# A change to a kernel

A Trainium2 kernel in raw Bass. Each change is traced through the code before it is run; then its result is given, and at the end why.

## The inputs

From the reference program:

~~~python
D_MODEL = 1024
BATCH = 1
SEQ = 512
DEPTH = 1
MIX_WIDTH = D_MODEL
GMLP_WIDTH = MIX_WIDTH // 2
RWKV_WIDTH = MIX_WIDTH - GMLP_WIDTH
HEAD_DIM = 64
GMLP_HEADS = GMLP_WIDTH // HEAD_DIM
RWKV_HEADS = RWKV_WIDTH // HEAD_DIM
CHUNK = 128
DECAY_LORA = 32
ICLR_LORA = 32
GATE_LORA = 96
RWKV_PROJ = 3 * RWKV_WIDTH + DECAY_LORA + ICLR_LORA + GATE_LORA
IN_WIDTH = 2 * GMLP_WIDTH + RWKV_PROJ
N_GROUPS = 4
EXPERTS_PER_GROUP = 8
N_EXPERTS = N_GROUPS * EXPERTS_PER_GROUP
TOP_K = 2
EXPERT_HIDDEN = 512
MOE_BLOCK = 128
RMS_EPS = 1e-6
LN_EPS = 1e-5
GN_EPS = 64e-5
DEPTH_2 = 2
PLE_DIM = 256
N_EVEN = (DEPTH_2 + 1) // 2
N_ODD = DEPTH_2 // 2
SSD_HEADS = 16
SSD_HEAD_DIM = 64
SSD_INNER = SSD_HEADS * SSD_HEAD_DIM
SSD_GROUPS = 2
SSD_HPG = SSD_HEADS // SSD_GROUPS
SSD_STATE = 128
SSD_CONV = 4
SSD_CHUNK = 128
SSD_XBC = SSD_INNER + 2 * SSD_GROUPS * SSD_STATE
SC_DIM = 1024
SC_CONV = 3
MIX_IN = SSD_INNER + SSD_XBC + SSD_HEADS + 3 * SC_DIM
MIX_OUT = SSD_INNER + SC_DIM
def setup_inputs(seed=0):
    out = dict(first_inputs(seed))
    for name, value in second_inputs(seed + 1).items():
        if name != "x":
            out[name + "_2"] = value
    return out
def setup_inputs(seed=0):
    import zlib
    import numpy as np
    out = dict(_drawn_inputs(seed))
    spreads = {}
    factors = {'ada_b': 4.974,
     'norm1_g': 3.462,
     'gmlp_ln_w': 7.621,
     'gmlp_ln_b': 29.05,
     'gmlp_bs': 3.46,
     'rwkv_w2': 6.962,
     'rwkv_a0': 2.727,
     'rwkv_k_k': 26.138,
     'rwkv_k_a': 5.449,
     'rwkv_gn_w': 27.071,
     'rwkv_gn_b': 46.335,
     'norm2_g': 3.524,
     'router_group_b': 8.0,
     'router_expert_b': 22.628,
     'ssd_conv_b_2': 8.0,
     'ssd_d_2': 4.399,
     'ssd_norm_w_2': 29.595,
     'b_qkv_2': 8.0,
     'attn_sinks_2': 8.0,
     'b_o_2': 5.052,
     'b_ple_gate_2': 8.0}
    for name, (base, spread) in spreads.items():
        noise = np.random.default_rng([zlib.crc32(name.encode()), seed]).standard_normal(out[name].shape)
        drawn = base * np.exp(spread * noise) if base else spread * noise
        out[name] = jnp.asarray(drawn.astype(out[name].dtype))
    for name, factor in factors.items():
        out[name] = (out[name] * factor).astype(out[name].dtype)
    return out
~~~

## The kernel

This version passes the check below. Parts that the changes do not touch are left out, as marked.

~~~python
from contextlib import ExitStack
import numpy as np
import concourse.bass as bass
from concourse import mybir
ALU = mybir.AluOpType
ACT = mybir.ActivationFunctionType
AX = mybir.AxisListType
F32 = mybir.dt.float32
I32 = mybir.dt.int32
F32R = mybir.dt.float32r
P = 128
SEQ = 512
# ... lines 13 to 17 left out
RAW = 4
RING = 8
UNIT = 2048
# ... lines 21 to 29 left out
FT = FF // P
# ... lines 31 to 83 left out
def cols(lo, hi):
    return slice(lo, hi)
# ... lines 86 to 105 left out
def dense_plan():
# ... lines 107 to 109 left out
    def mat(group, key, layer, columns, k0=0, nk=KT):
        n = len(range(*columns.indices(1 << 20))) if isinstance(columns, slice) else len(columns)
        unit(group, nk, n, lambda a: rows(a[key][layer], k0, nk, columns))
    for j in range(8):
        mat(("ada", j), "ada_w", 0, cols(256 * j, 256 * j + 256))
    for h in range(2):
        mat(("zv",), "w_in", 0, cols(512, 1024), 4 * h, 4)
    for name, lo in (("zu", 0), ("r", 1024), ("k", 1536), ("v", 2048)):
        for j in range(2):
            mat((name, j), "w_in", 0, cols(lo + 256 * j, lo + 256 * j + 256))
    mat(("lora_wa",), "w_in", 0, cols(2560, 2624))
    mat(("lora_g",), "w_in", 0, cols(2624, 2720))
    for j in range(8, 24):
        mat(("ada", j), "ada_w", 0, cols(256 * j, 256 * j + 256))
    for j in range(4):
        mat(("w_out", j), "w_out", 0, cols(256 * j, 256 * j + 256))
    n_first = len(plan)
    for j in range(8):
        mat(("sc_ch", j), "w_in_mix_2", 0,
            np.r_[3600 + P * j:3728 + P * j, 4624 + P * j:4752 + P * j])
    for j in range(4):
        mat(("sc_b", j), "w_in_mix_2", 0, cols(2576 + 256 * j, 2832 + 256 * j))
    for j in range(6):
        mat(("xbc", j), "w_in_mix_2", 0, cols(1024 + 256 * j, 1280 + 256 * j))
# ... lines 134 to 142 stand in the diff
                unit(("gu", layer, j), KT, 256, lambda a, j=j: np.concatenate(
                    [rows(a["w_ffn_gate_2"][layer], 0, 8, cols(P * j, P * j + P)),
                     rows(a["w_ffn_up_2"][layer], 0, 8, cols(P * j, P * j + P))], 2))
            for j in range(4):
                for k0, nk in HALF_UNITS[half]:
                    mat(("down", layer, half, j), "w_ffn_down_2", layer, cols(256 * j, 256 * j + 256), k0, nk)
        mat(("ple_w", layer), "w_ple_2", layer, cols(0, 1024), 0, 2)
        for j in range(4):
            mat(("ple_g", layer, j), "w_ple_gate_2", layer, cols(256 * j, 256 * j + 256))
    ffn(0)
    for j in range(4):
        mat(("q", j), "w_qkv_2", 0, Q_CHANNELS[256 * j:256 * j + 256])
    mat(("kk",), "w_qkv_2", 0, cols(1024, 1280))
    mat(("vv",), "w_qkv_2", 0, cols(1280, 1536))
    for j in range(4):
        unit(("wo", j), KT, 256, lambda a, j=j: rows(
            np.asarray(a["w_o_2"][0])[Q_CHANNELS], 0, 8, cols(256 * j, 256 * j + 256)))
    ffn(1)
    return plan, n_first
PLAN, N_FIRST = dense_plan()
MOE_UNITS = 6 * N_EXP
SPLIT_UNITS = [i for i, p in enumerate(PLAN) if p[0][0] not in ("ada",)]
SPLIT_NO = {i: n for n, i in enumerate(SPLIT_UNITS)}
UNITS_OF = {}
# ... lines 167 to 211 left out
AUX = aux_plan()
AUX_NO = {name: i for i, name in enumerate(AUX)}
# ... lines 214 to 231 left out
class Steps:
    def __init__(self, eng, sem):
        self.eng, self.sem, self.n = eng, sem, 0
    def __call__(self, ins):
        self.n += 1
        ins.then_inc(self.sem, 1)
        self.eng.wait_ge(self.sem, self.n)
def last_unit(group):
    return UNITS_OF[group][-1][0]
def build(nc, x_t, params, w_dense, p_t, w_moe, out_t, stop=None):
    ctx = ExitStack()
    with ctx:
        at_byte = [SBUF_AT]
        def sb(name, cols_):
            at = at_byte[0]
            at_byte[0] += -(-cols_ * 4 // 32) * 32
            return nc.alloc_sbuf_tensor_at(name, [P, cols_], F32, offset=at)
        sem = Named(nc, ctx)
# ... lines 250 to 259 left out
        psD = ctx.enter_context(nc.psum_tensor("psD", [P, 2, 2, 512], F32))
# ... lines 261 to 266 left out
        def pc(name, j=None, n=1):
            lo, w = PCOL[name]
# ... lines 269 to 273 left out
        X, H, YC = area(0, 8), area(4096, 8), area(8192, 8)
        XF, HF, YF = flat(0, 4096), flat(4096, 4096), flat(8192, 4096)
        o = 12288
        R, K, V, KK, A, C, E = (area(o + 2048 * i, 4) for i in range(7))
# ... lines 278 to 288 left out
        def ring_of(u, nk, nco):
            lo = (u % RAW) * UNIT
            return ring[:, lo:lo + nk * nco].rearrange("p (k n) -> p k n", k=nk)
        def bank(name):
            return psA[:, AUX_NO[name] % 4, :]
        def dbank(group):
            return psD[:, GROUP_NO[group] % 2, :, :]
        def ready(eng, name):
            eng.wait_ge(sem("aux_ready"), AUX_NO[name] + 1)
        def freed(name):
            return sem(f"aux_free{AUX_NO[name] % 4}")
        def group_ready(eng, group):
            eng.wait_ge(sem("units_done"), last_unit(("zv",) if group[0] == "zv" else group) + 1)
        def group_freed(group):
            return sem(f"pair_free{GROUP_NO[group] % 2}")
        def loaded(eng, u):
            eng.wait_ge(sem(f"ring_full{u % RAW}"), 16 * (u // RAW + 1))
        def parts_of(u, nk, nco):
            lo = 2 * (SPLIT_NO[u] % 2) * UNIT
            return [ring_r[:, lo + UNIT * i:lo + UNIT * i + nk * nco].rearrange("p (k n) -> p k n", k=nk)
                    for i in range(2)]
        def area_r(lo, tiles):
            if (lo, tiles) not in rounded:
                rounded[lo, tiles] = nc.alloc_sbuf_tensor_at(f"rounded{lo}_{tiles}", [P, tiles * SEQ], F32R,
                                                             offset=arena_at + 4 * lo)
            return rounded[lo, tiles][:, :].rearrange("p (k t) -> p k t", k=tiles)
        def parts(hi, lo, tiles):
            return area_r(hi, tiles), area_r(lo, tiles)
        class Ahead:
# ... lines 318 to 325 left out
            def leave(self, group):
                self(last_unit(("zv",) if group[0] == "zv" else group) + 2)
        def part_ready(eng, name, k):
            eng.wait_ge(sem("x_lo"), PART_NO[(name, k)] + 1)
        def part_hi_ready(eng, name, k):
            eng.wait_ge(sem("x_hi"), PART_NO[(name, k)] + 1)
# ... lines 332 to 355 left out
        at = [0]
        def take_small(n, *shape):
            lo = at[0]
# ... lines 359 to 518 left out
        def moe_act(act, step, root, ahead, x_hi):
# ... lines 520 to 528 left out
            act.activation(GE, GD, ACT.Exp).then_inc(sem("logit_exp"), 1)
            for m in range(4):
                if m == 2:
                    act.wait_ge(sem("logit_diff"), 2)
                    act.activation(E2, E2, ACT.Exp).then_inc(sem("logit_exp"), 1)
                for h in range(2):
                    n_ = ("ht", m, h)
                    ready(act, n_)
                    act.activation(HT[:, m, 512 * h:512 * h + 512], bank(n_), ACT.Copy).then_inc(freed(n_), 1)
                    act.wait_ge(freed(n_), AUX_NO[n_] // 4 + 1)
# ... lines 539 to 619 left out
        def moe_vector(dve, step, take, inv_sqrt, ahead, x_lo):
# ... lines 621 to 633 left out
            dve.nop().then_inc(freed(sb2), 1)
# ... lines 635 to 661 left out
            dve.tensor_tensor(E2, M2, M1, ALU.subtract).then_inc(sem("logit_diff"), 1)
# ... lines 663 to 720 left out
            def m_cut(E, j):
                dve.wait_ge(sem("m_hi"), E.unit(j) + 1)
                hi, lo_ = expert_parts(E.place(j, PARTS))
                dve.tensor_tensor(lo_, slot_tile(E.place(j, RAW)), hi, ALU.subtract).then_inc(sem("m_lo"), 1)
            def x_rest(E, buf):
                dve.wait_ge(sem("xe_hi"), E.e + 1)
                dve.tensor_tensor(XEP[buf][1], x_banks, XEP[buf][0], ALU.subtract).then_inc(sem("xe_lo"), 1)
            def h_rest(E):
                dve.wait_ge(sem("ht_hi"), E.e)
                dve.tensor_tensor(HTP[1][:, 0, :], h_bank, HTP[0][:, 0, :], ALU.subtract).then_inc(sem("ht_lo"), 1)
# ... lines 731 to 780 left out
            for k in range(4):
                dve.nop().then_inc(freed(("comb", k)), 1)
# ... lines 783 to 791 left out
        def moe_tensor(pe, aux, filled, dense, colsum, product, keep_clock, token_sums, spread):
# ... lines 793 to 851 left out
            for n in range(4):
                pe.wait_ge(sem(f"aux_free{n}"), (AUX_NO[("idx",)] - n) // 4 + 1)
# ... lines 854 to 957 left out
        YS2, BC = area(4096, 16), area(12288, 4)
# ... lines 959 to 962 left out
        GB = [flat(25600 + 512 * i, 512) for i in range(4)]
        CE = [flat(27648 + 512 * i, 512) for i in range(4)]
        CBM = [flat(29696 + 512 * g, 512) for g in range(2)]
        BTOK = flat(30720, 1024).rearrange("p (c g n) -> p c g n", c=4, g=2)
        XDE = flat(31744, 1024)
        ACST, DTT, DEC, DEE = (flat(32768 + 64 * i, 64) for i in range(4))
        acst, dtt, dee = (t.rearrange("p (c h) -> p c h", c=4) for t in (ACST, DTT, DEE))
        dec = DEC.rearrange("p (h c) -> p h c", h=16)
        ZT = [GB[0], GB[1], GB[2], GB[3]]
# ... lines 972 to 978 stand in the diff
        SGT = [flat(24576 + 512 * i, 512) for i in range(2)]
        TH = [flat(25600 + 512 * i, 512) for i in range(2)]
        SQ2K = area(26624, 8)
        PT = area(30720, 2)
        SIG, PT_P = area(12288, 8), parts(24576, 25600, 2)
        PLE = area(16384, 8)
        Q_P = parts(20480, 26624, 8)
# ... lines 986 to 990 left out
        CONST_R = area_r(32000, 1)[:, 0, :]
# ... lines 992 to 1019 left out
        def second_act(act, step, root, ahead, x_hi):
            for j in range(8):
# ... lines 1022 to 1026 left out
                act.activation(GB[j % 2], dbank(g)[:, 0, :], ACT.Copy).then_inc(sem("sc_c"), 1)
                ahead.leave(g)
            for q in range(12):
# ... lines 1030 to 1034 left out
                act.activation(dst, dbank(g)[:, b, :], ACT.Identity, scale=pc("conv_w", 36 + q),
                               bias=pc("conv_b", q)).then_inc(sem("conv_a"), 1)
                act.wait_ge(sem("conv_b"), q + 1)
                act.activation(dst, dst, ACT.Silu).then_inc(sem("xbc_done"), 1)
                if b == 1:
                    ahead.leave(g)
            ahead.leave(("dt",))
            act.wait_ge(sem("dt_abs"), 1)
            act.activation(DT[2][0:16], DT[1][0:16], ACT.Exp, scale=-1.0).then_inc(sem("dt_exp"), 1)
            act.activation(gain[0:16, 56:57], pc("a_log")[0:16], ACT.Exp).then_inc(sem("dt_exp"), 1)
            for c in range(4):
                n_ = ("bct", c)
                ready(act, n_)
                act.activation(BTOK[:, c].rearrange("p g n -> p (g n)"), bank(n_)[:, 0:256], ACT.Copy)\
                   .then_inc(freed(n_), 1)
            act.wait_ge(sem("last_in"), 1)
            act.activation(DEE, DEE, ACT.Exp).then_inc(sem("last_exp"), 1)
            act.activation(DEC, DEC, ACT.Exp).then_inc(sem("last_exp"), 1)
            for h in range(16):
                n_ = ("acs", h)
# ... lines 1055 to 1064 stand in the diff
            for j in range(8):
                g = ("z", j // 2)
                if j % 2 == 0:
                    ahead.enter(g)
                    group_ready(act, g)
                if j >= 4:
                    act.wait_ge(sem("z_mul"), j - 3)
# ... lines 1072 to 1082 stand in the diff
                    act.wait_ge(sem("y_norm"), j + 1)
                    x_hi(YS_HI[j], YS2[:, j, :])
            ahead.leave(("mix_out", 3))
            def layer_norm(n, root_done=lambda: None, part_done=lambda k: None):
                for k in range(KT):
                    act.wait_ge(sem("ln_c"), KT * n + k + 1)
                    act.activation(SQ2K[:, k, :], X[:, k, :], ACT.Square).then_inc(sem("ln_sq"), 1)
                root(stat)
                root_done()
                which, layer = ("mix", "ffn")[n % 2], n // 2
                bias = [pc(f"ln_{which}_b", 8 * layer + k) for k in range(KT)]
                for k in range(KT):
                    act.wait_ge(sem("ln_s"), KT * n + k + 1)
                    x_hi(X_P[0][:, k, :], X[:, k, :], bias=bias[k])
                    part_done(k)
                for k in range(KT):
                    part_ready(act, (("gu", "ple")[n % 2], layer), k)
                    act.activation(X[:, k, :], X[:, k, :], ACT.Identity, bias=bias[k]).then_inc(sem("ln_x"), 1)
            for layer in range(2):
                if layer == 1:
# ... lines 1103 to 1106 left out
                    for i in range(N_ATT + 4):
                        if i < N_ATT:
# ... lines 1109 to 1116 left out
                            for o_ in range(2):
                                act.activation(pb[:, o_, :], sc[:, o_, :], ACT.Exp, bias=st[:, 2 + o_:3 + o_],
                                               accum_out=st[:, 4 + o_:5 + o_])\
                                   .then_inc(sem("att_exp") if o_ == 0 else freed(n_), 1)
                            act.activation(st[:, 6:8], st[:, 6:8], ACT.Exp).then_inc(sem("att_exp"), 1)
                        if 2 <= i < N_ATT + 2:
# ... lines 1123 to 1128 left out
                            act.activation(PTB[k % 2][:, 0:2 * w], bank(n_)[:, 0:2 * w], ACT.Copy)\
                               .then_inc(freed(n_), 1)
                        if 3 <= i < N_ATT + 3:
# ... lines 1132 to 1135 left out
                            act.activation(OA[:, j, P * n:P * n + P], bank(n_)[:, 0:P], ACT.Copy)\
                               .then_inc(freed(n_), 1)
                    n_ = ("pv", N_ATT - 1)
                    act.wait_ge(freed(n_), AUX_NO[n_] // 4 + 1)
# ... lines 1140 to 1169 left out
                def ple_copy(h):
                    g = ("ple_w", layer, h)
                    act.wait_ge(sem("ple_part"), 4 * layer + h + 1)
                    for b in range(2):
                        ins = act.activation(PLE[:, 2 * h + b, :], dbank(g)[:, b, :], ACT.Copy)
                    ins.then_inc(group_freed(g), 1)
# ... lines 1176 to 1184 left out
                for j in range(4):
# ... lines 1186 to 1188 left out
                    for b in range(2):
                        ins = act.activation(SIG[:, 2 * j + b, :], dbank(g)[:, b, :], ACT.Sigmoid,
                                             bias=pc("b_ple", 8 * layer + 2 * j + b))
                    ins.then_inc(group_freed(g), 1)
# ... lines 1193 to 1197 left out
        def second_vector(dve, step, take, inv_sqrt, ahead, x_lo):
            def done_with(g):
                dve.nop().then_inc(group_freed(g), 1)
            for j in range(8):
# ... lines 1202 to 1206 left out
                dve.tensor_tensor(pr, GB[j % 2], dbank(g)[:, 1, :], ALU.mult).then_inc(sem("sc_prod"), 1)
# ... lines 1208 to 1260 left out
            step(dve.tensor_copy(SELH[0:16], ident[0:16, 0:16].unsqueeze(2).to_broadcast([16, 16, P])))
            last = acs.rearrange("h (c t) -> h c t", c=4)[:, :, P - 1]
            dl = DT[6][0:16, 0:64].rearrange("p (h c) -> p h c", h=16)
            step(dve.tensor_tensor(dl, ident[0:16, 0:16].unsqueeze(2).to_broadcast([16, 16, 4]),
                                   last.unsqueeze(1).to_broadcast([16, 16, 4]), ALU.mult))
            dve.nop().then_inc(sem("acs_ready"), 1)
            n_ = ("da_t",)
            ready(dve, n_)
            step(dve.tensor_copy(ACST, bank(n_)[:, 0:64]))
            take(n_, dve.tensor_copy(DTT, bank(n_)[:, 64:128]))
            n_ = ("last",)
# ... lines 1272 to 1277 stand in the diff
                    n_ = ("xst", c, h)
                    ready(dve, n_)
                    take(n_, dve.tensor_tensor(
                        XDT[:, c, 512 * h:512 * h + 512].rearrange("p (h v) -> p h v", h=8),
                        bank(n_).rearrange("p (h v) -> p h v", h=8),
                        dtt[:, c, 8 * h:8 * h + 8].unsqueeze(2).to_broadcast([P, 8, HD]), ALU.mult))
            dve.nop().then_inc(sem("xdt"), 1)
            for g in range(2):
                n_ = ("cb", g)
                ready(dve, n_)
                take(n_, dve.tensor_tensor(CBM[g].rearrange("p (c t) -> p c t", c=4),
                                           bank(n_).rearrange("p (c t) -> p c t", c=4),
                                           pair[:, 1, :].unsqueeze(1).to_broadcast([P, 4, P]), ALU.mult))
            dve.wait_ge(sem("last_exp"), 2)
            for c in range(3):
                if c > 0:
                    ready(dve, ("stt", c - 1, 1))
                step(dve.tensor_tensor(XDE.rearrange("p (h v) -> p h v", h=16),
                                       XDT[:, c, :].rearrange("p (h v) -> p h v", h=16),
                                       dee[:, c, :].unsqueeze(2).to_broadcast([P, 16, HD]), ALU.mult))
                dve.nop().then_inc(sem("xde"), 1)
                for g in range(2):
                    n_ = ("stt", c, g)
                    hs_ = slice(512 * g, 512 * g + 512)
                    if c > 0:
                        step(dve.tensor_tensor(HIN[c][:, hs_].rearrange("p (h v) -> p h v", h=8),
                                               HIN[c - 1][:, hs_].rearrange("p (h v) -> p h v", h=8),
                                               dec[:, 8 * g:8 * g + 8, c:c + 1].to_broadcast([P, 8, HD]), ALU.mult))
                        ready(dve, n_)
                        take(n_, dve.tensor_tensor(HIN[c][:, hs_], HIN[c][:, hs_], bank(n_), ALU.add))
                    else:
                        ready(dve, n_)
                        take(n_, dve.tensor_copy(HIN[c][:, hs_], bank(n_)))
            dve.nop().then_inc(sem("hin"), 1)
            def head_out(j):
                n_ = ("yd", j)
                ready(dve, n_)
                take(n_, dve.scalar_tensor_tensor(YS2[:, j, :], YS2[:, j, :], pc("d_skip", j), bank(n_),
                                                  ALU.mult, ALU.add))
            for h in range(16):
                n_ = ("acs", h)
# ... lines 1319 to 1339 stand in the diff
                    ahead.enter(g)
                dve.wait_ge(sem("z_silu"), j + 1)
                if j % 2 == 1:
                    done_with(g)
# ... lines 1344 to 1355 stand in the diff
                take(n_, dve.tensor_scalar(small[:, :], bank(n_), 1.0 / 512, 1e-5, ALU.mult, ALU.add))
                inv_sqrt(dve.nop(), small[:, :])
                for j in range(4 * g, 4 * g + 4):
                    dve.scalar_tensor_tensor(YS2[:, j, :], YS2[:, j, :], pc("ssd_nw", j), small[:, :],
                                             ALU.mult, ALU.mult).then_inc(sem("y_norm"), 1)
                for j in range(4 * g, 4 * g + 4):
                    ys_lo(j)
            def layer_norm(n):
# ... lines 1364 to 1370 left out
                dve.nop().then_inc(freed(m_), 1)
# ... lines 1372 to 1376 left out
                for k in range(KT + 1):
# ... lines 1378 to 1380 left out
                    if k >= 1:
                        part_hi_ready(dve, (("gu", "ple")[n % 2], layer), k - 1)
                        dve.scalar_tensor_tensor(X_P[1][:, k - 1, :], X[:, k - 1, :],
                                                 pc(f"ln_{which}_b", 8 * layer + k - 1), X_P[0][:, k - 1, :],
                                                 ALU.add, ALU.subtract).then_inc(sem("x_lo"), 1)
                dve.wait_ge(sem("ln_s"), KT * (n + 1))
                dve.nop().then_inc(freed(b_), 1)
# ... lines 1388 to 1406 left out
            for layer in range(2):
# ... lines 1408 to 1415 left out
                for half in range(2):
                    for j in GATE_TILES[half]:
# ... lines 1418 to 1426 left out
                        dve.tensor_tensor(HID_P[1][:, j % HS, :], TH[j % 2], HID_P[0][:, j % HS, :],
                                          ALU.subtract).then_inc(sem("x_lo"), 1)
# ... lines 1429 to 1457 left out
        def attention(dve, step, take, done_with, ahead):
# ... lines 1459 to 1496 left out
            def norm(i):
# ... lines 1498 to 1501 left out
                dve.wait_ge(freed(("sc", i)), AUX_NO[("sc", i)] // 4 + 1)
# ... lines 1503 to 1511 left out
        def second_tensor(pe, aux, filled, dense, colsum, weights, product, tile_of, token_sums, spread_stat):
# ... lines 1513 to 1524 left out
            for c in range(4):
                cs = slice(P * c, P * c + P)
# ... lines 1527 to 1542 left out
            for g in range(2):
                out = aux(("cb", g))
                for c in range(4):
                    cs = slice(P * c, P * c + P)
                    mm = pe.matmul(out[:, cs], BC[:, g, cs], BC[:, 2 + g, cs], start=True, stop=True)
                filled(mm)
            for c in range(4):
                n_ = ("bct", c)
                pe.wait_ge(freed(n_), AUX_NO[n_] // 4 + 1)
# ... lines 1552 to 1561 left out
            for j in range(8):
# ... lines 1563 to 1566 left out
                pe.wait_ge(sem("head_ce"), 2 * j + 2)
                pe.wait_ge(sem("head_g"), 2 * j + 2)
                for o_ in range(2):
                    h = 2 * j + o_
                    for c in range(4):
                        cs = slice(P * c, P * c + P)
                        dst = out[HD * o_:HD * o_ + HD, cs]
                        mm = pe.matmul(dst, XDT[:, c, HD * h:HD * h + HD], GB[h % 4][:, cs], start=True, stop=(c == 0))
                        if c > 0:
                            mm = pe.matmul(dst, HIN[c - 1][:, HD * h:HD * h + HD], CE[h % 4][:, cs],
                                           start=False, stop=True)
# ... lines 1578 to 1589 stand in the diff
                n = GROUP_NO[g]
                pe.wait_ge(sem(f"pair_free{n % 2}"), n // 2)
                u, nk, nco = UNITS_OF[g[:2]][0]
                w = weights(u, nk, nco)
                for b in range(2):
                    off = 256 * h + P * b
                    for k in range(2):
                        part_ready(pe, ("pt", layer), k)
                        mm = product(psD[:, n % 2, b, :], [v[:, k, off:off + P] for v in w],
# ... lines 1599 to 1603 left out
            def layer_norm(n):
# ... lines 1605 to 1608 left out
                for k, src in enumerate([ln_part(n), X[:, 6, :], X[:, 7, :]]):
# ... lines 1610 to 1623 left out
            for layer in range(2):
                if layer == 1:
# ... lines 1626 to 1631 left out
                    u, nk, nco = UNITS_OF[g][0]
# ... lines 1633 to 1641 left out
                    for i in range(N_ATT + 3):
                        if i < N_ATT:
                            n, j, w_ = att(i)
                            k0 = P * n + P - w_
# ... lines 1646 to 1658 left out
                        if i >= 3:
# ... lines 1660 to 1664 left out
                            pe.wait_ge(freed(n_), AUX_NO[n_] // 4 + 1)
# ... lines 1666 to 1674 left out
                    pe.wait_ge(freed(n_), AUX_NO[n_] // 4 + 1)
# ... lines 1676 to 1678 left out
                for half in range(2):
                    for j in GATE_TILES[half]:
                        dense(("gu", layer, j), xr, at=("gu", layer) if j == 0 else None)
                    for j in range(4):
                        dense(("down", layer, half, j),
                              lambda k: (HID_P[0][:, k % HS, :], HID_P[1][:, k % HS, :]),
                              at=("hid", layer) if j == 0 else None, order=lambda k, half=half: FT // 2 * half + k)
# ... lines 1686 to 1697 left out
        def _(sp_):
            sp_.dma_start(XF, x_t).then_inc(sem("x_in"), 16)
            sp_.dma_start(par[:, :], params).then_inc(sem("par_in"), 16)
            def load(i):
                _, nk, nco, _ = PLAN[i]
# ... lines 1703 to 1707 left out
                lo = (i % RAW) * UNIT
                sp_.dma_start(ring[:, lo:lo + nk * nco], w_dense[i, :, 0:nk * nco])\
                   .then_inc(sem(f"ring_full{i % RAW}"), 16)
            for i in range(N_FIRST):
                load(i)
                if PLAN[i][0] == ("lora_g",):
                    for n, g in ((1, "lora_wa"), (0, "lora_g")):
                        at = g1_at if n == 0 else g2_at
                        sp_.wait_ge(sem("units_done"), last_unit((g,)) + 1)
                        sp_.dma_start(ring[:, at:at + UNIT], w_dense[len(PLAN) + n]).then_inc(sem(f"gm{n + 1}_in"), 16)
# ... lines 1718 to 1770 left out
        def _(act):
# ... lines 1772 to 1777 left out
            def cut(n):
                u = SPLIT_UNITS[n]
                _, nk, nco, _ = PLAN[u]
# ... lines 1781 to 1783 left out
                act.activation(parts_of(u, nk, nco)[0], ring_of(u, nk, nco), ACT.Copy).then_inc(sem("w_hi"), 1)
            ahead = Ahead(cut)
            ahead.limit = last_unit(("lora_g",))
            def x_hi(dst, src, **kw):
                act.activation(dst, src, ACT.Identity if kw else ACT.Copy, **kw).then_inc(sem("x_hi"), 1)
# ... lines 1789 to 1791 left out
            def mod_row(c, j, at, dst):
                n_ = ("mr", c, j)
                ready(act, n_)
                act.activation(dst[:, 256 * at:256 * at + 256], bank(n_)[:, 0:256], ACT.Copy)\
                   .then_inc(freed(n_), 1)
# ... lines 1797 to 1802 left out
            for k in range(KT):
                act.wait_ge(sem("xn1"), 1)
                act.activation(H[:, k, :], H[:, k, :], ACT.Identity, scale=gain[:, k:k + 1],
                               bias=mod[:, k:k + 1]).then_inc(sem("h1"), 1)
# ... lines 1807 to 1823 left out
            for name, buf in (("r", R), ("k", K), ("v", V)):
                for h in range(2):
                    ahead.enter((name, h))
                    group_ready(act, (name, h))
                    for b in range(2):
                        j = 2 * h + b
                        act.activation(buf[:, j, :], dbank((name, h))[:, b, :], ACT.Identity,
                                       scale=gain[:, 8 + n:9 + n]).then_inc(sem("shift_a"), 1)
                        n += 1
                    ahead.leave((name, h))
            for g, w, i in LORAS:
                ahead.enter(g)
                group_ready(act, g)
                act.activation(LO[0:w, i, :], dbank(g)[0:w, 0, :], ACT.Identity,
                               scale=gain[0:w, 8 + n:9 + n]).then_inc(sem("shift_a"), 1)
# ... lines 1839 to 1844 left out
            for j in range(4):
                ready(act, ("wl", j))
                act.activation(C[:, j, :], bank(("wl", j)), ACT.Sigmoid, bias=pc("w0", j))\
                   .then_inc(freed(("wl", j)), 1)
            for j in range(4):
                ready(act, ("al", j))
                act.activation(A[:, j, :], bank(("al", j)), ACT.Sigmoid, bias=pc("a0", j))\
                   .then_inc(freed(("al", j)), 1)
# ... lines 1853 to 1857 left out
            act.activation(gain[:, 32:48], gain[:, 48:64], ACT.Exp).then_inc(sem("chunk_gain"), 1)
            for k_ in range(3):
                act.wait_ge(sem("cum"), k_ + 1)
                if k_ == 0:
                    ready(act, ("gm", 3))
                    act.activation(VTMP, EF, ACT.Exp).then_inc(sem("decay_exp"), 1)
                elif k_ == 1:
                    act.activation(CF, CF, ACT.Exp).then_inc(sem("decay_exp"), 1)
                else:
                    act.activation(EF, EF, ACT.Exp, scale=-1.0).then_inc(sem("decay_exp"), 1)
            for c in range(NCH):
                for nm, buf in (("bt", BTK), ("kt", KTK), ("vt", VTK)):
# ... lines 1870 to 1872 left out
                    act.activation(buf, bank((nm, c)), ACT.Copy).then_inc(freed((nm, c)), 1)
                for lv in range(LEVELS):
                    for q in range(2):
                        ready(act, ("u", c, lv, q))
                        act.activation(UI[:, 512 * q:512 * q + 512], bank(("u", c, lv, q)), ACT.Copy)\
                           .then_inc(freed(("u", c, lv, q)), 1)
# ... lines 1879 to 1884 left out
                act.activation(UU, bank(("u0", c)), ACT.Copy).then_inc(freed(("u0", c)), 1)
                ready(act, ("sa", c))
                act.activation(SAS, bank(("sa", c)), ACT.Copy).then_inc(freed(("sa", c)), 1)
                ready(act, ("y", c))
                act.activation(V[:, :, P * c:P * c + P],
                               bank(("y", c)).rearrange("p (j t) -> p j t", j=4), ACT.Copy)\
                   .then_inc(freed(("y", c)), 1)
# ... lines 1892 to 1909 left out
        def _(dve):
            step = Steps(dve, sem("dve_step"))
            asked = [0]
            def inv_sqrt(ins, ap):
                asked[0] += 1
                ins.then_inc(sem("root_in"), 1)
# ... lines 1916 to 1924 left out
            def take(name, ins):
                ins.then_inc(freed(name), 1)
                dve.wait_ge(freed(name), AUX_NO[name] // 4 + 1)
            def cut(n):
                u = SPLIT_UNITS[n]
                _, nk, nco, _ = PLAN[u]
                hi, lo_ = parts_of(u, nk, nco)
                dve.wait_ge(sem("w_hi"), n + 1)
                dve.tensor_tensor(lo_, ring_of(u, nk, nco), hi, ALU.subtract).then_inc(sem("w_lo"), 1)
            ahead = Ahead(cut)
            ahead.limit = last_unit(("lora_g",))
            def x_lo(name, k, both, src):
                part_hi_ready(dve, name, k)
                dve.tensor_tensor(both[1][:, k, :], src, both[0][:, k, :], ALU.subtract).then_inc(sem("x_lo"), 1)
            dve.wait_ge(sem("par_in"), 16)
            lo = PCOL["mu_r"][0]
# ... lines 1941 to 1946 left out
            for k in range(KT):
                ins = dve.tensor_tensor(H[:, k, :], X[:, k, :], small[:, :], ALU.mult)
# ... lines 1949 to 1971 left out
            for name, buf in (("r", R), ("k", K), ("v", V)):
                for h in range(2):
                    ahead.enter((name, h))
                    for b in range(2):
                        j = 2 * h + b
                        dve.wait_ge(sem("shift_a"), n + 1)
                        ins = dve.scalar_tensor_tensor(
                            buf[:, j, 1:SEQ], dbank((name, h))[:, b, 0:SEQ - 1], pc("mu_r", n),
                            buf[:, j, 1:SEQ], ALU.mult, ALU.add)
                        ins.then_inc(sem("shift_b"), 1)
# ... lines 1982 to 1996 left out
            for j in range(4):
                ins = dve.tensor_scalar(KK[:, j, :], K[:, j, :], pc("k_k", j), None, ALU.mult)
            step(ins)
            dve.nop().then_inc(sem("kk_raw"), 1)
            for j in range(4):
                dve.wait_ge(freed(("al", j)), AUX_NO[("al", j)] // 4 + 1)
# ... lines 2003 to 2064 left out
            for c in range(NCH):
# ... lines 2066 to 2087 left out
                for lv in range(LEVELS):
                    if lv == 0:
                        dve.wait_ge(sem("lm"), LEVELS * c + 1)
                        step(dve.tensor_tensor(xtv, lmv[0], idb, ALU.add))
                        for q in range(2):
                            n_ = ("u", c, lv, q)
                            ready(dve, n_)
                            dve.wait_ge(freed(n_), AUX_NO[n_] // 4 + 1)
# ... lines 2096 to 2101 left out
                    for q in range(2):
                        qs = slice(512 * q, 512 * q + 512)
                        for nm, buf in (("xn", XI), ("xt", XT))[lv == LEVELS - 1:]:
# ... lines 2105 to 2108 left out
                            dve.tensor_tensor(buf[:, qs], buf[:, qs], bank(n_), ALU.add).then_inc(freed(n_), 1)
                        dve.wait_ge(freed(n_), AUX_NO[n_] // 4 + 1)
                        dve.nop().then_inc(sem("x_new"), 1)
                    if lv in (2, 4):
                        n_ = ("mo", c, lv // 2 - 1)
                        ready(dve, n_)
                        lo = 16 + 8 * c + 4 * (lv // 2 - 1)
                        dve.tensor_tensor(mod[:, lo:lo + 4], bank(n_)[:, 0:4], pc("ada_b", lo, 4), ALU.add)\
                           .then_inc(freed(n_), 1)
# ... lines 2118 to 2132 left out
            for c in range(NCH):
                dve.wait_ge(freed(("y", c)), AUX_NO[("y", c)] // 4 + 1)
# ... lines 2135 to 2176 left out
        def _(pe):
# ... lines 2178 to 2187 left out
            def weights(u, nk, nco):
                pe.wait_ge(sem("w_lo"), SPLIT_NO[u] + 1)
                return parts_of(u, nk, nco)
            def product(out, w, x, start, stop_):
                for i, (a, b) in enumerate(((1, 0), (0, 1), (0, 0))):
                    mm = pe.matmul(out, w[a], x[b], start=start and i == 0, stop=stop_ and i == 2)
                return mm
            WARM = {"yc": 8, "x0": 6, "z": 3, ("gu", 0): 2, ("gu", 1): 2, "oa": 3}
# ... lines 2196 to 2209 stand in the diff
                        off, width = offs[b], widths[b]
                        return product(psD[0:width, n % 2, b, :], [v[:, k, off:off + width] for v in w],
                                       rhs(order(k0 + k)), k0 + k == 0, k0 + k == total - 1)
                    if at is not None:
                        for k in range(nk):
                            part_ready(pe, at, order(k0 + k))
                            for b in range(len(widths)):
                                mm = column(b, k)
                    else:
                        for b in range(len(widths)):
                            for k in range(nk):
                                mm = column(b, k)
                    mm.then_inc(sem("units_done"), 1)
                    k0 += nk
# ... lines 2224 to 2244 left out
            def modulation(c, j, unit):
                out = aux(("mr", c, j))
                u, nk, nco = UNITS_OF[("ada", unit)][0]
                loaded(pe, u)
                w = ring_of(u, nk, nco)
                at = PCOL["c"][0]
# ... lines 2251 to 2255 left out
            def to_column(name, row, n, last):
                out = aux(name)
                pe.wait_ge(freed(last), AUX_NO[last] // 4 + 1)
# ... lines 2259 to 2308 left out
            for c in range(NCH):
# ... lines 2310 to 2327 left out
                for lv in range(LEVELS):
# ... lines 2329 to 2341 left out
                    for q in range(2):
                        n_ = ("u", c, lv, q)
                        if lv < LEVELS - 1:
                            out = aux(("xn", c, lv, q))
                            pe.wait_ge(freed(n_), AUX_NO[n_] // 4 + 1)
# ... lines 2347 to 2351 left out
                        pe.wait_ge(freed(n_), AUX_NO[n_] // 4 + 1)
# ... lines 2353 to 2371 left out
                pe.wait_ge(freed(("u0", c)), AUX_NO[("u0", c)] // 4 + 1)
# ... lines 2373 to 2377 left out
                pe.wait_ge(freed(("sa", c)), AUX_NO[("sa", c)] // 4 + 1)
# ... lines 2379 to 2393 left out
            for c in range(NCH):
                pe.wait_ge(freed(("y", c)), AUX_NO[("y", c)] // 4 + 1)
# ... lines 2396 to 2413 left out
def kernel(**inputs):
# ... lines 2415 to 2417 left out
    dense = np.zeros((len(PLAN) + 2, P, UNIT), np.float32)
    dense[-2], dense[-1] = gm1(a), gm2(a)
    for i, (_, nk, nco, fill) in enumerate(PLAN):
# ... lines 2421 to 2436 left out
~~~

## The check

Each version is built for the chip and then run in the instruction-level simulator with its race detector on. The run must end, and the outputs must be finite and agree with the reference within bounds. A version can fail by a data race, a semaphore race, a deadlock, NaN or inf, wrong values, a read of memory that it has not written, or a refusal by the build. The simulator fills memory that was never written with NaN and refuses most reads of bytes that still belong to an earlier tile.

## Change 1, to the kernel above

~~~diff
--- before.py
+++ after.py
@@ -134,9 +134,8 @@
     mat(("dt",), "w_in_mix_2", 0, cols(2560, 2576))
     for j in range(4):
         mat(("z", j), "w_in_mix_2", 0, cols(256 * j, 256 * j + 256))
-    for j in range(4):
-        for h in (1, 0):
-            mat(("mix_out", j), "w_out_mix_2", 0, cols(256 * j, 256 * j + 256), 8 * h)
+    for j, h in ((0, 1), (1, 1), (0, 0), (1, 0), (2, 1), (2, 0), (3, 1), (3, 0)):
+        mat(("mix_out", j), "w_out_mix_2", 0, cols(256 * j, 256 * j + 256), 8 * h)
     def ffn(layer):
         for half in range(2):
             for j in GATE_TILES[half]:
@@ -972,7 +971,7 @@
         SQ = flat(14336, 4096)
         SQK = area(14336, 8)
         Z_P = parts(18432, 27648, 8)
-        YS_HI = [area_r(lo, 8)[:, k, :] for lo in (18432, 27648) for k in range(8)]
+        YS_HI = [area_r(lo, n)[:, k, :] for lo, n in ((18432, 8), (22528, 6), (31744, 2)) for k in range(n)]
         YS_LO = area_r(4096, 16)
         X_P = parts(4096, 8192, 8)
         HID_P = parts(12288, 18432, HS)
@@ -1055,10 +1054,13 @@
                 ready(act, n_)
                 if h >= 4:
                     ready(act, ("yd", h // 2 - 2))
-                act.wait_ge(sem("seg_min"), h + 1)
-                act.activation(CE[h % 4], bank(n_), ACT.Exp).then_inc(freed(n_), 1)
-                act.wait_ge(sem("seg"), h + 1)
-                act.activation(GB[h % 4], GB[h % 4], ACT.Exp).then_inc(sem("seg_exp"), 1)
+                act.activation(CE[h % 4], bank(n_), ACT.Exp).then_inc(sem("head_exp"), 1)
+                for c in range(4):
+                    cs = slice(P * c, P * c + P)
+                    ins = act.activation(GB[h % 4][:, cs], bank(n_)[:, cs], ACT.Exp, bias=acst[:, c, h:h + 1])
+                ins.then_inc(freed(n_), 1)
+                if h == 13:
+                    ahead.leave(("z", 0))
             ready(act, ("yd", 7))
             for k in range(KT):
                 x_hi(Z_P[0][:, k, :], X[:, k, :])
@@ -1072,11 +1074,13 @@
                 act.activation(ZT[j % 4], dbank(g)[:, j % 2, :], ACT.Silu).then_inc(sem("z_silu"), 1)
                 if j % 2 == 1:
                     ahead.leave(g)
+                if j == 5:
+                    for k in range(8, 16):
+                        x_hi(YS_HI[k], YS2[:, k, :])
             for j in range(8):
                 act.wait_ge(sem("z_mul"), j + 1)
                 act.activation(SQK[:, j, :], YS2[:, j, :], ACT.Square).then_inc(sem("y_sq"), 1)
-            for j in range(8, 16):
-                x_hi(YS_HI[j], YS2[:, j, :])
+            ahead(last_unit(("mix_out", 0)))
             for g in range(2):
                 root(small[:, :])
                 for j in range(4 * g, 4 * g + 4):
@@ -1272,6 +1276,7 @@
             ready(dve, n_)
             step(dve.tensor_copy(DEC, bank(n_)[:, 0:64]))
             take(n_, dve.tensor_tensor(dee, bank(n_)[:, 0:64].rearrange("p (h c) -> p c h", h=16), acst, ALU.subtract))
+            step(dve.tensor_scalar(ACST, ACST, -1.0, None, ALU.mult))
             dve.nop().then_inc(sem("last_in"), 1)
             for c in range(4):
                 for h in range(2):
@@ -1319,21 +1324,21 @@
                 ready(dve, n_)
                 if h >= 4:
                     ready(dve, ("yd", h // 2 - 2))
-                gb = GB[h % 4].rearrange("p (c t) -> p c t", c=4)
-                sb_ = acst[:, :, h:h + 1].to_broadcast([P, 4, P])
-                dve.tensor_tensor(gb, bank(n_).rearrange("p (c t) -> p c t", c=4), sb_, ALU.min)\
-                   .then_inc(sem("seg_min"), 1)
-                dve.wait_ge(sem("seg_min"), h + 1)
-                dve.tensor_tensor(gb, gb, sb_, ALU.subtract).then_inc(sem("seg"), 1)
+                dve.wait_ge(sem("head_exp"), h + 1)
+                dve.tensor_tensor(CE[h % 4], CE[h % 4], BC[:, 2 + h // 8, :], ALU.mult).then_inc(sem("head_ce"), 1)
                 dve.wait_ge(freed(n_), AUX_NO[n_] // 4 + 1)
-                dve.tensor_tensor(CE[h % 4], CE[h % 4], BC[:, 2 + h // 8, :], ALU.mult).then_inc(sem("head_ce"), 1)
-                dve.wait_ge(sem("seg_exp"), h + 1)
-                dve.tensor_tensor(GB[h % 4], GB[h % 4], CBM[h // 8], ALU.mult).then_inc(sem("head_g"), 1)
+                dve.scalar_tensor_tensor(GB[h % 4], GB[h % 4], 1.0, CBM[h // 8], ALU.min, ALU.mult)\
+                   .then_inc(sem("head_g"), 1)
                 if h % 2 == 1 and h >= 3:
                     head_out(h // 2 - 1)
             head_out(7)
+            ahead.leave(("z", 0))
             for k in range(KT):
                 x_lo("z", k, Z_P, X[:, k, :])
+            def ys_lo(j):
+                part_hi_ready(dve, "ys", j)
+                dve.tensor_tensor(YS_LO[:, j, :], YS2[:, j, :], YS_HI[j], ALU.subtract)\
+                   .then_inc(sem("x_lo"), 1)
             for j in range(8):
                 g = ("z", j // 2)
                 if j % 2 == 0:
@@ -1344,12 +1349,10 @@
                 dve.tensor_tensor(YS2[:, j, :], YS2[:, j, :], ZT[j % 4], ALU.mult).then_inc(sem("z_mul"), 1)
                 if j % 2 == 1:
                     ahead.leave(g)
-            def ys_lo(j):
-                part_hi_ready(dve, "ys", j)
-                dve.tensor_tensor(YS_LO[:, j, :], YS2[:, j, :], YS_HI[j], ALU.subtract)\
-                   .then_inc(sem("x_lo"), 1)
-            for j in range(8, 16):
-                ys_lo(j)
+                if j == 5:
+                    for k in range(8, 16):
+                        ys_lo(k)
+            ahead(last_unit(("mix_out", 0)))
             for g in range(2):
                 n_ = ("gss", g)
                 ready(dve, n_)
@@ -1578,12 +1581,18 @@
                 filled(mm)
             for j in range(2, 4):
                 dense(("z", j), tile_of(Z_P), at="z" if j == 2 else None)
+            def mix_out(j, part, at=None):
+                dense(("mix_out", j), lambda k: (YS_HI[k], YS_LO[:, k, :]), at=at, order=lambda k: (k + 8) % 16,
+                      part=part)
+            mix_out(0, 0, "ys")
             for g in range(2):
                 pe.wait_ge(sem("y_sq"), 4 * g + 4)
                 colsum(("gss", g), lambda k: SQK[:, 4 * g + k, :], 4)
-            for j in range(4):
-                dense(("mix_out", j), lambda k: (YS_HI[k], YS_LO[:, k, :]),
-                      at="ys" if j == 0 else None, order=lambda k: (k + 8) % 16)
+            mix_out(1, 0)
+            mix_out(0, 1, "ys")
+            mix_out(1, 1)
+            for j in range(2, 4):
+                mix_out(j, None)
             xr = tile_of(X_P)
             def ple(layer, h):
                 g = ("ple_w", layer, h)
@@ -2196,14 +2205,18 @@
             def keep_clock(bank_, n):
                 for _ in range(n):
                     pe.matmul(bank_, ones, masks[:, 0:SEQ], start=True, stop=True)
-            def dense(group, rhs, widths=(P, P), at=None, order=lambda k: k):
+            def dense(group, rhs, widths=(P, P), at=None, order=lambda k: k, part=None):
                 n = GROUP_NO[group]
-                if n >= 2:
+                if n >= 2 and part != 1:
                     pe.wait_ge(sem(f"pair_free{n % 2}"), n // 2)
-                keep_clock(psD[:, n % 2, 0, :], WARM.get(at, 0))
+                if part != 1:
+                    keep_clock(psD[:, n % 2, 0, :], WARM.get(at, 0))
                 units = UNITS_OF[group]
                 k0, total = 0, sum(nk for _, nk, _ in units)
-                for u, nk, nco in units:
+                for i, (u, nk, nco) in enumerate(units):
+                    if part is not None and i != part:
+                        k0 += nk
+                        continue
                     w = weights(u, nk, nco)
                     offs = [sum(widths[:b]) for b in range(len(widths))]
                     def column(b, k):
~~~

### Trace

1. Hunks in order.
 - Plan: the mix_out units become (0,1),(1,1),(0,0),(1,0),(2,1),(2,0),(3,1),(3,0).
 - `YS_HI`: tiles 8..15 move from 27648 to 22528 (six tiles) and 31744 (two).
 - ACT heads: `seg_min`, `seg`, `seg_exp` go; `head_exp` is new; GB comes from four Exps out of PSUM with bias `acst`; `freed(n_)` moves to the last of them; `leave(("z",0))` is added at h=13.
 - ACT z loop: `x_hi` for ys 8..15 at j=5, then `ahead(last_unit(("mix_out",0)))`.
 - DVE: ACST is negated; the head body is rewritten with `scalar_tensor_tensor`; `leave(("z",0))` is added after `head_out(7)`; `ys_lo` is defined earlier and runs at j=5; the same `ahead` call is added.
 - PE: mix_out 0 and 1 are split into parts around gss; `dense` gets `part`.

2. Plan order against PE order. Let z3's unit be Z. Units: Z+1 (0,h1), Z+2 (1,h1), Z+3 (0,h0), Z+4 (1,h0), Z+5/Z+6 group 2, Z+7/Z+8 group 3. PE runs `mix_out(0,0)`, `(1,0)`, `(0,1)`, `(1,1)`, then 2 and 3, hence Z+1..Z+8 in ascending order. `units_done` is a count in that order, and `group_ready` waits for `last_unit+1`: Z+4 for group 0 and Z+5 for group 1, each reached exactly when that group's second part ends. Consistent.

3. `dense` with `part`. Part 0: i=0, k0=0, `order` gives 8..15, matching weight rows from k0=8. Part 1 skips i=0 with `k0 += nk`, so k0=8 and `order(8+k)` is 0..7, matching h=0. Start is set only at k0+k==0, stop only at 15. Could `keep_clock` wipe the open sum? It is under `if part != 1`, and "ys" is not in `WARM`. Could group 1 wipe group 0? The page on PSUM in the Trainium skill says a starting matmul clears bits only over its own bank and quadrants. Consecutive groups take `n % 2` opposite in `psD`, with one 2 KiB bank per b. That holds provided GROUP_NO numbers the four groups consecutively; its construction is left out.

4. Pair waits. `mix_out(0,0)` waits for z2's pair: DVE's `done_with(g)` at j=5, before `ys_lo`. `mix_out(1,0)` waits for z3's pair, freed at j=7. Part 1 skips the wait but its own part 0 already took the pair. mix_out 2 needs group 0 drained, which needs Z+3 done; it is issued later. No cycle here.

5. Cuts and deadlock. `leave` calls `self(last_unit+2)`; two split buffers suggest that a cut of u needs u-2 done (those lines are left out). ACT at j=5 leaves z2 and cuts Z+1, after `group_ready` on z2. At j=7 it cuts Z+2. The new `ahead(Z+3)` needs Z+1 done: PE needs ys parts 8..15, made by ACT and DVE at j=5, and the pair of z2. Both engines are past those points when they make this call. The squares are issued before ACT's call, so gss gets `y_sq`. DVE's call waits for ACT's `w_hi`, which is on the way. Part 1 then needs ys 0..7, which follow gss, and gss sits before `(1,0)` on PE. Later DVE cuts to Z+5 do not block: group 0 needs only Z+3. No cycle found.

6. Early `leave(("z",0))` at h=13 cuts z2 and so wants z0 done. Where z0 is multiplied is left out, but z2 is the first with `at="z"` and nothing but `filled(mm)` separates the yd loop from it, so z0 is issued before the final yd matmuls. At h=13 ACT has already supplied heads 0..13, so PE can proceed through yd 6 and up to the wait for head 15. DVE is still free to do those heads, because its own `leave` comes after `head_out(7)`. A z0 issued anywhere up to that wait does not hang.

7. Part numbering. `x_hi` order on ACT remains z 0..7, ys 8..15, ys 0..7; `x_lo` on DVE likewise. The counts in `PART_NO` still match. In-place `YS_LO` over YS2: `part_hi_ready` lets DVE overwrite a tile only after ACT has read it.

8. YS_HI placement. z3 still reads `Z_P` (18432..22528 and 27648..31744) when ACT writes ys 8..15 at j=5. The old place would have clashed; the new ranges 22528..25600 and 31744..32768 touch neither Z_P nor ZT (25600..27648). The second is XDE, whose last reader is the stt matmuls, before yd. The first's owner is on left-out lines, and ACT has passed `ready(act, ("yd", 7))`. Does PT arrive too soon? PT (30720) lay inside the old YS_HI, so its load already had to follow mix_out. SGT belongs to the FFN.

9. `CONST_R` at 32000..32512 overlaps YS_HI[14] and [15]. Who writes it, and when? The write is not printed. ACT's lines from the heads to the layer loop show none; DVE's lines after `ys_lo` are partly left out. It also overlaps XDE, so it is filled after the scan. This remains the unseen risk.

10. ACST sign. `dee` reads the positive value and `take` waits for it; then `step(... -1.0 ...)` completes before the `last_in` nop. ACT waits for `last_in` before its Exps. Bias `acst[:, c, h:h+1]` is [P,1] fp32, legal. Result is exp(acs_t − acs_s), the same quantity as before where t ≥ s.

11. Overflow where t < s? The old `min` preceded Exp; now Exp may return a large value or +inf there. DVE does `min` with 1.0 and then multiplies by CBM, which carries the mask `pair[:, 1, :]`: min(inf,1)·0 = 0. No inf times 0 occurs, and GB is finite before PE reads it. A strictly intermediate inf is possible with large decay; `a_log` and dt values are not shown.

12. Head synchronisation. h=0: ACT writes CE[0], increments `head_exp` to 1, then four GB slices; the last increments `freed`. The Trainium skill gives ScalarE a strict FIFO queue, so the last covers the earlier slices. DVE waits for `head_exp` 1, multiplies CE, waits for `freed`, then GB. h=4 reuses slot 0 after `ready yd 0`, which PE fills only after reading heads 0 and 1. h=15 reuses slot 3 after yd 5, covering head 11. Each bank is freed once, and ACT is now its only reader, so no DVE read outlives it. `seg_min`, `seg` and `seg_exp` vanish with all their waits. First GB/CE writes at h=0 follow `last_in`, after the sc-phase DVE reads; aux order puts earlier PE reads before acs 0.

13. Weighing. No printed line fails. The riskiest new access is ACT writing YS_HI[8..15] while z3 runs, closed by the disjoint ranges and `ready(act, ("yd", 7))`. Remaining doubt: the writer of `CONST_R`, and an intermediate inf that the min removes. A pass is the forecast.

Verdict before the run: it passes the check (chance of passing: 77 in 100).

### Result

The version produced NaN or inf.

~~~text
NonfiniteError: dt.float32@psA_set+512:[[2048, 128], [1, 128]]_acted has 9 nonfinite elements, 0.054931640625%
~~~

## Why change 1 failed

Another version passed the same check. Against the failing version:

~~~diff
--- before.py
+++ after.py
@@ -1054,11 +1054,19 @@
                 ready(act, n_)
                 if h >= 4:
                     ready(act, ("yd", h // 2 - 2))
-                act.activation(CE[h % 4], bank(n_), ACT.Exp).then_inc(sem("head_exp"), 1)
-                for c in range(4):
-                    cs = slice(P * c, P * c + P)
-                    ins = act.activation(GB[h % 4][:, cs], bank(n_)[:, cs], ACT.Exp, bias=acst[:, c, h:h + 1])
-                ins.then_inc(freed(n_), 1)
+                if h % 2 == 0:
+                    act.wait_ge(sem("seg"), h // 2 + 1)
+                    act.activation(CE[h % 4], bank(n_), ACT.Exp).then_inc(freed(n_), 1)
+                    act.activation(GB[h % 4], GB[h % 4], ACT.Exp).then_inc(sem("seg_exp"), 1)
+                else:
+                    act.activation(CE[h % 4], bank(n_), ACT.Exp)
+                    for c in range(4):
+                        cs = slice(P * c, P * c + P)
+                        ins = act.activation(GB[h % 4][:, cs], bank(n_)[:, cs], ACT.Relu, bias=acst[:, c, h:h + 1],
+                                             scale=-1.0)
+                    ins.then_inc(freed(n_), 1)
+                    act.wait_ge(freed(n_), AUX_NO[n_] // 4 + 1)
+                    act.activation(GB[h % 4], GB[h % 4], ACT.Exp, scale=-1.0).then_inc(sem("seg_exp"), 1)
                 if h == 13:
                     ahead.leave(("z", 0))
             ready(act, ("yd", 7))
@@ -1276,7 +1284,6 @@
             ready(dve, n_)
             step(dve.tensor_copy(DEC, bank(n_)[:, 0:64]))
             take(n_, dve.tensor_tensor(dee, bank(n_)[:, 0:64].rearrange("p (h c) -> p c h", h=16), acst, ALU.subtract))
-            step(dve.tensor_scalar(ACST, ACST, -1.0, None, ALU.mult))
             dve.nop().then_inc(sem("last_in"), 1)
             for c in range(4):
                 for h in range(2):
@@ -1319,18 +1326,26 @@
                 ready(dve, n_)
                 take(n_, dve.scalar_tensor_tensor(YS2[:, j, :], YS2[:, j, :], pc("d_skip", j), bank(n_),
                                                   ALU.mult, ALU.add))
-            for h in range(16):
+            def head_start(h):
                 n_ = ("acs", h)
                 ready(dve, n_)
                 if h >= 4:
                     ready(dve, ("yd", h // 2 - 2))
-                dve.wait_ge(sem("head_exp"), h + 1)
+                for c in range(4):
+                    cs, at_s = slice(P * c, P * c + P), acst[:, c, h:h + 1]
+                    ins = dve.tensor_scalar(GB[h % 4][:, cs], bank(n_)[:, cs], at_s, at_s, ALU.min, ALU.subtract)
+                ins.then_inc(sem("seg"), 1)
+            def head_end(h):
+                dve.wait_ge(sem("seg_exp"), h + 1)
                 dve.tensor_tensor(CE[h % 4], CE[h % 4], BC[:, 2 + h // 8, :], ALU.mult).then_inc(sem("head_ce"), 1)
-                dve.wait_ge(freed(n_), AUX_NO[n_] // 4 + 1)
-                dve.scalar_tensor_tensor(GB[h % 4], GB[h % 4], 1.0, CBM[h // 8], ALU.min, ALU.mult)\
-                   .then_inc(sem("head_g"), 1)
+                dve.tensor_tensor(GB[h % 4], GB[h % 4], CBM[h // 8], ALU.mult).then_inc(sem("head_g"), 1)
                 if h % 2 == 1 and h >= 3:
                     head_out(h // 2 - 1)
+            for h in range(17):
+                if h < 16 and h % 2 == 0:
+                    head_start(h)
+                if h >= 1:
+                    head_end(h - 1)
             head_out(7)
             ahead.leave(("z", 0))
             for k in range(KT):
~~~

The message counts nine nonfinite elements in the result of an activation that reads `psA` at offset 512, 128 columns wide: 9/16384 = 0.0549%. Bank 1, columns 0 to 127, fits the c = 0 trip of `act.activation(GB[h % 4][:, cs], bank(n_)[:, cs], ACT.Exp, bias=acst[:, c, h:h + 1])`. The head is not named. Of the lines that the repair changes, only this one activates a 128-column slice of a bank.

With ACST negated, the argument is acs_t − acs_s. Acs falls along a chunk, so for t < s the argument is positive; past about 88.7, fp32 Exp overflows. The replaced code took `ALU.min` of the bank and `sb_` before `ALU.subtract`, keeping the argument at or below zero. The change clamps only afterwards, with `ALU.min` against 1.0.

The repair cures it. Even heads restore `ALU.min, ALU.subtract` before Exp. Odd heads form `ACT.Relu` of acs_s − acs_t with `scale=-1.0`, then Exp with `scale=-1.0`. It also drops the negation of ACST.

The message shows the deciding rule: the result of the activation itself is checked, so inf on the way fails. On a chip the code's later `min` with 1.0 turns +inf into 1 and the masked CBM makes it 0, so likely only the checker objects; not run.

The trace in hindsight. Step 11 went wrong. It noticed that "Exp may return a large value or +inf there", then concluded "No inf times 0 occurs, and GB is finite before PE reads it". It assumed that only what PE reads is judged, although the check lists NaN or inf as a fault of its own, beside its demand that the outputs be finite. Step 13 repeated this with "an intermediate inf that the min removes". The removed `ALU.min` before `ACT.Exp`, set beside the added one after it, showed the argument losing its upper bound. The magnitude of the decay was not printed, but a sum over up to 127 tokens needs only about 0.7 per token.

Step 12 also took ScalarE's strict FIFO queue as proof that the last slice's increment covers the earlier slices. The conclusion itself did no harm: the passing version keeps that form for odd heads. Step 9's doubt about `CONST_R` did not materialise; the repair leaves that placement alone.

To carry over. When a clamp moves from before an Exp to after it, bound the Exp's argument on the masked half too: a result that a later `min` and mask discard still counts as inf where the result of the activation itself is checked.
